# A change to a kernel

A Trainium2 kernel in raw Bass. Each change is traced through the code before it is run; then its result is given, and at the end why.

## The inputs

From the reference program:

~~~python
D_MODEL = 1024
BATCH = 1
SEQ = 256
DEPTH = 2
GRID_W = 64
CTX_LEN = 256
BLOCK = 128
ROPE_BASE = 10000.0
EPS = 1e-6
NEG_INF = -1e30
DA_HEADS = 4
DA_DIM = 32
DA_VDIM = 2 * DA_DIM
HY_WIDTH = 256
HY_SHORT = 3
HY_BANDS = 16
HY_EMB = 1 + 2 * HY_BANDS
HY_FF = 64
HY_SHIFT = 0.05
HY_FAST_DECAY = 0.3
HY_SLOW_DECAY = 1.5
HY_TARGET = 1e-2
WA_HEADS = 4
WA_KV_HEADS = 2
WA_GROUP = WA_HEADS // WA_KV_HEADS
WA_DIM = 64
WINDOW = 128
CF_WIDTH = 256
CF_TAPS = 31
N_BRANCH = 4
BRANCH_W = 256
N_GROUPS = 4
EXP_PER_GROUP = 4
N_EXPERTS = N_GROUPS * EXP_PER_GROUP
TOP_K = 2
D_EXPERT = 512
MOE_BLOCK = 256
OFF_A = 0
W_A = 4 * DA_HEADS * DA_DIM + DA_HEADS * DA_VDIM
OFF_B = OFF_A + W_A
W_B = 3 * HY_WIDTH
OFF_C = OFF_B + W_B
W_C = (WA_HEADS + 2 * WA_KV_HEADS) * WA_DIM
OFF_D = OFF_C + W_C
W_D = 2 * CF_WIDTH
OFF_G = OFF_D + W_D
D_IN = OFF_G + N_BRANCH * D_MODEL
kernel_name = 'hybrid_diffusion_trunk'
~~~

The reference program's inputs, by name, type and shape:

~~~text
x: float32 [1, 256, 1024]
c: float32 [1, 1024]
ctx: float32 [1, 256, 1024]
c_ctx: float32 [1024]
w_mod: float32 [2, 1024, 6144]
b_mod: float32 [2, 6144]
norm1_g: float32 [2, 1024]
norm2_g: float32 [2, 1024]
w_in: float32 [2, 1024, 6656]
b_gate: float32 [2, 4096]
da_qn: float32 [2, 32]
da_kn: float32 [2, 32]
da_lam: float32 [2, 4, 32]
da_subln: float32 [2, 64]
hy_conv_w: float32 [2, 3, 768]
hy_conv_b: float32 [2, 768]
hf_w1: float32 [2, 33, 64]
hf_b1: float32 [2, 64]
hf_w2: float32 [2, 64, 64]
hf_b2: float32 [2, 64]
hf_w3: float32 [2, 64, 64]
hf_b3: float32 [2, 64]
hf_w4: float32 [2, 64, 512]
hf_freq: float32 [2, 64]
hy_bias: float32 [2, 256]
wa_qn: float32 [2, 64]
wa_kn: float32 [2, 64]
wa_sink: float32 [2, 4]
cf_dw_w: float32 [2, 31, 256]
cf_dw_b: float32 [2, 256]
cf_ln_g: float32 [2, 256]
cf_ln_b: float32 [2, 256]
w_branch: float32 [2, 4, 256, 1024]
w_out: float32 [2, 1024, 1024]
w_rg: float32 [2, 1024, 4]
b_rg: float32 [2, 4]
w_re: float32 [2, 1024, 16]
b_re: float32 [2, 16]
w1: float32 [2, 16, 1024, 512]
w3: float32 [2, 16, 1024, 512]
w2: float32 [2, 16, 512, 1024]
~~~

## The kernel

This version passes the check below. Parts that the changes do not touch are left out, as marked.

~~~python
import math
from contextlib import ExitStack
import concourse.bass as bass
from concourse import mybir
import numpy as np
ALU = mybir.AluOpType
ACT = mybir.ActivationFunctionType
AX = mybir.AxisListType
F32 = mybir.dt.float32
I32 = mybir.dt.int32
U32 = mybir.dt.uint32
P = 128
D = 1024
KD = D // P
DEPTH = 2
SEQ = 256
TILES = 4
# ... lines 18 to 36 left out
R_QN, R_KN, R_WQ, R_WK, R_BR, R_SINK, R_LAM = 0, 32, 64, 128, 192, 212, 216
# ... lines 38 to 93 left out
    before = (i[:, None] < i[None]) / 256.0
# ... lines 95 to 102 left out
    at, off = {}, 0
    for n, a in parts.items():
        at[n] = (off, a.shape[1])
# ... lines 106 to 110 left out
def live(l):
    return TILES if l < DEPTH - 1 else 2
def with_side(l):
    return live(l) == TILES
def room(l):
    return HALF + (SIDE if with_side(l) else 0)
# ... lines 117 to 125 left out
MORE_MAX = max(more_blocks(l) for l in range(DEPTH)) * NE * P
HEADS_OF = {"A": (0, 1, 2, 3), "C": (0, 2, 1, 3)}
# ... lines 128 to 138 left out
def settled(groups):
    groups, i = list(groups), 1
    while i < len(groups):
        kinds = [g[0][1][0] for g in groups]
        if kinds[i] in ("yA", "yC") and kinds[i - 1] in ("pTA", "pTC"):
            j = i + 1
            while j < len(groups) and kinds[j] not in ("gate", "br", "pTA", "pTC", "yM"):
                j += 1
            if j < len(groups) and kinds[j] in ("gate", "br"):
                groups.insert(j, groups.pop(i))
                i = j
        i += 1
    return [s for g in groups for s in g]
def mod_steps(l, chunks):
    out = []
    for c in chunks:
        out += [("T", ("mod", l, c)), ("S", ("modrow", l, c))]
# ... lines 156 to 162 left out
def filter_groups(l):
    net = [[("T", ("hf", l, n)), ("V", ("hfarg", l, n)), ("S", ("hfsin", l, n))] for n in (1, 2, 3)]
# ... lines 165 to 168 left out
def norm_steps(l, n, tiles):
    out = [("S", ("sq", l, n, t)) for t in tiles]
    out += [("V", ("rstd", l, n, tiles[0], tiles[-1] + 1))]
    out += [("V", ("scale", l, n, t)) for t in tiles]
    return out
def modulated_half(l, n, half):
    out = [("V", ("modfin", l, n, half))]
    for k in range(4 * half, 4 * half + 4):
        out += [("T", ("hT", l, n, k)), ("V" if k % 2 else "S", ("hTout", l, n, k))]
# ... lines 178 to 183 stand in the diff
    pads = [("V", ("pads", l)), ("S", ("lamexp", l)), ("V", ("lam", l))]
    if l == 0:
        net, spectrum = filter_groups(l)
        first = [mod_steps(l, [c]) for c in range(4)]
        squares, normed = norm_steps(l, 1, range(TILES))[:TILES], norm_steps(l, 1, range(TILES))[TILES:]
        o = pads + net[0] + first[0][:2] + net[1] + first[0][2:] + squares[:2] + net[2] + squares[2:] + normed
        o += first[2][:2] + net[3] + first[2][2:] + modulated_half(l, 1, 0) + net[4]
        o += [("T", ("zD", l, 2))] + first[1][:2] + [("T", ("zD", l, 0))] + spectrum[0] + first[1][2:]
# ... lines 192 to 198 stand in the diff
    zc_ = [[("T", ("zC", l, t)), ("S", ("zCout", l, t))] for t in range(TILES)]
# ... lines 200 to 206 stand in the diff
    o += [("V", ("vx", l))] + row_of[4] + zc_[1] + col_of[4]
    for i in range(2):
        o += [("T", ("vxT", l, i)), ("S", ("vxTout", l, i))]
    o += cfconv[1, 1] + row_of[5] + zc_[2] + col_of[5] + dft[0] + dft[1] + row_of[6] + dft[2] + dft[3] + col_of[6]
# ... lines 211 to 215 left out
    def gate_groups(bi, first):
        out = []
        for j in range(KD):
# ... lines 219 to 225 left out
            o += [("T", ("zAq", l, t)), ("S", ("zAqout", l, t))]
        o += [("T", ("zAk", l, t)), ("S", ("zAkout", l, t)), ("P", ("sqA", l, t)), ("V", ("ssA", l, t))]
    o += [("V", ("rsA", l))]
# ... lines 229 to 235 stand in the diff
        groups, turn = [], []
        for i in range(len(units) + 2):
# ... lines 238 to 244 left out
            groups += [group] if group else []
            if i >= 2:
                t, h = units[i - 2]
                groups += turn[:1]
                turn = turn[1:]
                groups += [[("T", ("pT" + b, l, t, h)), ("S", ("pTout" + b, l, t, h))]]
                if h == 3 and b == "C":
                    groups += [[("T", ("yC", l, t)), ("S", ("yToutC", l, t))]]
                elif h == 3:
                    groups += [[("T", ("yA", l, t)), ("S", ("ysqA", l, t))]]
                    turn = [[("T", ("yM", l, t)), ("V", ("yrA", l, t))], [("T", ("yR", l, t)), ("V", ("ynA", l, t))]]
        return groups + turn
    ahead = []
    for c in range(4 if l + 1 < DEPTH else 0):
# ... lines 259 to 262 left out
    half = len(units) // 2
    turns = [g for g in prepared("C") if g[0][0] == "T"]
    ropes = [[("V", ("rsC", l))]] + [g for g in prepared("C") if g[0][0] == "V"]
    o += settled(spread(conformer[12:] + spread(gate_groups(1, False), ahead),
                        units[:half] + spread(units[half:], ropes) + turns))
    o += settled(spread(gate_groups(0, False), attention("C")))
    net, spectrum = filter_groups(l + 1) if l + 1 < DEPTH else ([], [])
    o += merge(gate_groups(2, False), net)
    o += gate_steps(l, (4, 5))
    for t in range(tt):
        for hf in range(2):
            o += [("T", ("wo", l, t, hf))]
            if t == hf == 0 and spectrum:
                o += spectrum[0]
            if t == tt - 1 and hf == 1:
                o += [("S", ("sq", l, 2, u)) for u in range(t)] + [("V", ("rstd", l, 2, 0, t))]
            o += [("V", ("xup", l, t, hf))]
    o += [g[0] for g in spectrum[1:]]
    o += [("V", ("scale", l, 2, t)) for t in range(tt - 1)]
    normed = norm_steps(l, 2, [tt - 1])
    o += normed[:1] + [g[1] for g in spectrum[1:]] + normed[1:] + modulated_steps(l, 2)
    o += [("T", ("lg", l)), ("S", ("lgrow", l)), ("T", ("lgT", l)), ("V", ("lgout", l)), ("V", ("picks", l))]
    for t in range(tt):
        for hf in range(2):
            o += [("T", ("hb", l, t, hf)), ("S", ("hbout", l, t, hf))]
# ... lines 288 to 290 left out
    if not with_side(l):
        o += [("V", ("firstrows", l))]
    o += [("T", ("list", l)), ("V", ("list", l))]
    if with_side(l):
        o += [("V", ("sideslots", l)), ("T", ("sidelist", l)), ("V", ("sidelist", l))]
    o += [("V", ("weights1", l)), ("S", ("rexp", l)), ("V", ("weights2", l))]
    if not with_side(l):
        o += [("V", ("weighted", l))]
    o += [("V", ("rows", l))]
    o += [("T", ("experts", l)), ("S", ("experts", l)), ("V", ("experts", l)), ("P", ("experts", l))]
    o += [("V", ("diag", l))] if with_side(l) else []
# ... lines 302 to 313 stand in the diff
    if kind == "mod":
        return [("wmod", l, rest[0])]
    if kind in ("zD", "zDrest", "zAq", "zAk", "zC"):
# ... lines 317 to 328 left out
ORDER = [("S", ("silu", 0))] + [s for l in range(DEPTH) for s in layer_order(l)]
# ... lines 330 to 332 left out
    last = {c: n for n in STEPS["T"] for c in chunks_of(n)}
# ... lines 334 to 338 left out
    held, places, before = [None] * RING, [], []
# ... lines 340 to 353 left out
def readers(name):
    kind, l, rest = name[0], name[1], name[2:]
    one = {"mod": ("S", "modrow"), "modT": ("V", "modcol"),
           "zB": ("S", "zBout"), "hf": ("V", "hfarg"), "hf4": ("V", "hfwin"), "fnorm": ("V", "fnorms"),
# ... lines 358 to 363 left out
           "mix": ("V", "mixgate"), "list": ("V", "list"), "sidelist": ("V", "sidelist")}
    if kind in one:
        e, k = one[kind]
        return [(e, (k, l, *rest))]
    if kind == "modB":
# ... lines 369 to 374 stand in the diff
        return [("S" if rest[0] >= 2 else "V", ("zDout", l, *rest))]
    if kind in ("sA", "sC"):
        return [("S", ("ex" + kind[1], l, *rest[:2]))]
# ... lines 378 to 381 left out
    bank, earlier, last_in, held, at = {}, {}, {}, set(), 0
# ... lines 383 to 388 left out
        while at in held:
            at = (at + 1) % BANKS
        bank[name], earlier[name] = at, last_in.get(at)
# ... lines 392 to 394 left out
        at = (at + 1) % BANKS
# ... lines 396 to 402 left out
    at = {s: i for i, s in enumerate(ORDER)}
# ... lines 404 to 407 left out
def build_trunk(nc, xin, ccol, const, cols, rows, hfw, wr, wmod, win, wbr, wout, w1, w3, w2, out):
    with ExitStack() as ctx:
# ... lines 410 to 414 left out
        hT = sb("hT", [P, KD, 512])
        con = sb("con", [P, NCONST])
        col = sb("col", [P, DEPTH, NC])
        row = sb("row", [P, NR * DEPTH])
        hw = sb("hw", [64, HF_COLS])
        wrt = sb("wrt", [P, DEPTH, KD, 32])
        cc = sb("cc", [P, KD * 32])
# ... lines 422 to 432 left out
        ct = gtmp[:, 0, 0:KD * 32]
        mr = sb("mr", [P, 2, 512])
        side_act, side_up_part = mr[0:HALF, 0, :], mr[0:HALF, 1, :]
        mod = sb("mod", [P, DEPTH, 6, KD, 2])
        modt = sb("modt", [P, 4, 2])
        amp = sb("amp", [P, KD, 2])
# ... lines 439 to 466 left out
        zb = part(m, 0, 2, 2, 258)
# ... lines 468 to 474 left out
        hf = part(m, 4096, 2, 512)
# ... lines 476 to 479 left out
        sq = part(m, 5120, 2, 512)
# ... lines 481 to 485 left out
        xgT = part(m, 3072, KD, P)
# ... lines 487 to 495 left out
        both = part(m, 7952, TILES + 2, NE)
# ... lines 497 to 525 left out
        ee = [part(n_, 0, 2, 512), part(n_, 1024, 2, 512), sq]
        pt = part(n_, 2048, 4, 512)
        diag = part(n_, 2048, 2 * TILES, P)
        scales = part(n_, 4608, TILES, P)
# ... lines 530 to 532 left out
        y2 = hT[:, :, :].rearrange("p k n -> p (k n)").rearrange("p (t d) -> p t d", t=4)
        xn = wide[:, :].rearrange("p (t d) -> p t d", t=4)
        acc = wide[:, :].rearrange("p (k n) -> p k n", k=KD)
        ps = ctx.enter_context(nc.psum_tensor("ps", [P, BANKS, 512], F32))
# ... lines 537 to 552 left out
        def bank(name):
            return ps[:, bank_of(name), :]
        tensor_done, vector_done, scalar_done, pool_done = (
            sem("tensor_done"), sem("vector_done"), sem("scalar_done"), sem("pool_done"))
# ... lines 557 to 569 left out
        list_scattered = [sem(f"list_scattered{l}") for l in range(DEPTH)]
# ... lines 571 to 612 left out
        more_landed = [sem(f"more_landed{l}") for l in range(DEPTH)]
        more_list = [sem(f"more_list{l}") for l in range(DEPTH)]
        more_index = [sem(f"more_index{l}") for l in range(DEPTH)]
        more_gathered = [sem(f"more_gathered{l}") for l in range(DEPTH)]
        more_tensor = [sem(f"more_tensor{l}") for l in range(DEPTH)]
        more_vector = [sem(f"more_vector{l}") for l in range(DEPTH)]
        more_scalar = [sem(f"more_scalar{l}") for l in range(DEPTH)]
        more_stored = [sem(f"more_stored{l}") for l in range(DEPTH)]
        more_weights = sem("more_weights")
        done_of = {"T": tensor_done, "V": vector_done, "S": scalar_done, "P": pool_done}
        def tensor(*name):
            return COUNT["T"][name]
        def vector(*name):
            return COUNT["V"][name]
        def scalar(*name):
            return COUNT["S"][name]
# ... lines 629 to 650 left out
        early_landed = {at: sem("early_%s_%d_landed" % at) for at in early}
# ... lines 652 to 674 left out
        def last_reader(w, l):
            if with_side(l):
# ... lines 677 to 680 left out
        def _(sp):
# ... lines 682 to 715 left out
            for i, (name, _) in enumerate(CHUNKS):
                if BEFORE[i] is not None:
                    old, last = CHUNKS[BEFORE[i]]
                    if old[0] in experts_weights:
                        counted = PAIRS if with_side(old[1]) else (old[1] + 1) * PAIRS
# ... lines 721 to 725 left out
                if name[0] in experts_weights:
# ... lines 727 to 730 left out
                    if name[0] == "w1":
                        sp.wait_ge(tensor_done, tensor("yC", l, live(l) - 1))
                        sp.dma_start(odd_at["w1"], w1[l, 1]).then_inc(odd_landed["w1"], 16)
                        if l:
                            load_early(("w3", 0), ("w3", 1, 0), "attention")
                            sp.wait_ge(tensor_done, tensor("br", l, 2, KD - 1))
# ... lines 737 to 740 left out
                    if l:
                        sp.wait_ge(scalar_done, scalar("sq", l, 2, live(l) - 1))
                        load_early(("w1", 1), ("w1", 1, 1), "norm")
                    sp.wait_ge(tensor_done, tensor("hb", l, live(l) - 1, 1))
                    if with_side(l):
                        sp.wait_ge(side_gathered, 16)
                    sp.dma_start(odd_at["w3"], w3[l, 1]).then_inc(odd_landed["w3"], 16)
                    if not with_side(l):
                        load_early(("w3", 1), ("w3", 1, 1), "router")
                    sp.wait_ge(h2_stored, 16 * (live(l) + l * live(0)))
                    if not with_side(l):
                        sp.wait_ge(tokens_turned, base + 1)
                    sp.dma_start(odd_at["w2"], w2[l, 1]).then_inc(odd_landed["w2"], 16)
                    if not with_side(l):
# ... lines 755 to 775 left out
                    with sp.If(count > room(l)):
                        sp.wait_ge(last_reader("w2", l), base + PAIRS)
                        with sp.Fori(0, more_blocks(l)) as b:
                            with sp.Fori(0, NE) as e:
# ... lines 780 to 783 left out
                                if with_side(l):
# ... lines 785 to 810 left out
            for t in range(2):
                for half in range(2):
                    at = slice(half * 512, half * 512 + 512)
                    sp.wait_ge(vector_done, vector("xhalf", DEPTH - 1, t, half))
# ... lines 815 to 817 left out
        def _(pe):
# ... lines 819 to 825 left out
            for n, name in enumerate(STEPS["T"]):
# ... lines 827 to 832 left out
                if kind == "mod":
                    (ch,) = rest
                    use(("wmod", l, ch))
                    if ("mod", l, ch) == ("mod", 0, 0):
                        pe.wait_ge(vector_done, COUNT["V"][("pads", 0)])
                    w = chunk3(("wmod", l, ch))
                    for k in range(KD):
                        g = 32 * (k % 4)
                        last = pe.matmul(b[g:g + 32, :], cc[:, 32 * k:32 * k + 32], w[:, k, :],
                                         start=(k < 4), stop=(k >= 4), skip_group_check=True)
# ... lines 843 to 848 left out
                elif kind == "modB":
                    ch, v = rest
                    pe.wait_ge(vector_done, vector("modcol", l, ch))
                    for k in range(4):
                        gate = mod[:, l, ch // 2, ch % 2 * 4 + k, v:v + 1]
                        last = pe.transpose(b[:, k * P:(k + 1) * P], gate.broadcast_to([P, P]), ident)
                    last.then_inc(tensor_done, 1)
                elif kind == "hT":
                    nn, k = rest
                    T = TILES if nn == 1 else live(l)
                    for t in range(T):
                        pe.wait_ge(vector_done, vector("scale", l, nn, t))
# ... lines 861 to 866 stand in the diff
                        cn = ("win", l, 6 + 2 * bi + j // 4)
                        jj = j % 4
                    elif kind in ("zD", "zDrest"):
                        cn, jj = ("win", l, 0), rest[0]
                    else:
                        cn, jj = ("win", l, 1 + rest[0] // 4), rest[0] % 4
                    use(cn)
# ... lines 874 to 881 stand in the diff
                    last.then_inc(tensor_done, 1)
                elif kind in ("zAq", "zAk", "zC"):
# ... lines 884 to 889 stand in the diff
                        last = pe.matmul(b[:, 0:wid], hT[:, k, t * P:(t + 1) * P], w[:, k, 0:wid],
                                         start=(k == 0), stop=(k == KD - 1))
                    last.then_inc(tensor_done, 1)
                elif kind == "hf":
# ... lines 894 to 917 left out
                elif kind == "fdft":
# ... lines 919 to 921 left out
                    for i in range(2):
                        last = pe.matmul(b[:, 0:256], dft_c[:, i, j * P:(j + 1) * P], sides[:, i, side:side + 256],
                                         start=(i == 0), stop=(i == 1), skip_group_check=True)
                    if j == 0:
                        for i in range(2):
                            last = pe.matmul(b[0:32, 256:512], dft_c[:, i, 2 * P:2 * P + 32], sides[:, i, 0:256],
                                             start=(i == 0), stop=(i == 1), skip_group_check=True)
                    last.then_inc(tensor_done, 1)
                elif kind in ("lnmean", "lnvar"):
                    if kind == "lnmean":
                        pe.wait_ge(vector_done, vector("cfconv", l, 1, 1))
# ... lines 933 to 980 left out
                elif kind == "qkTA":
                    (t,) = rest
                    pe.wait_ge(vector_done, vector("ropeA", l, t))
                    for j in range(0 if t < live(l) else 2, 4):
                        last = pe.transpose(b[:, j * P:(j + 1) * P], za[:, t, j * P:(j + 1) * P], ident)
# ... lines 986 to 992 stand in the diff
                    last.then_inc(tensor_done, 1)
                elif kind == "sA":
                    t, h, i = rest
# ... lines 996 to 1015 left out
                elif kind == "yA":
# ... lines 1017 to 1019 left out
                    for j in range(2):
                        for k in range(nk):
                            for half in range(2):
                                h = 2 * j + half
                                last = pe.matmul(b[half * 64:half * 64 + 64, j * P:(j + 1) * P],
                                                 za[:, k0 + k, 512 + h * 64:576 + h * 64], pt[:, h, k * P:(k + 1) * P],
                                                 start=(k == 0), stop=(k == nk - 1), skip_group_check=True)
                    last.then_inc(tensor_done, 1)
                elif kind == "yM":
                    (t,) = rest
                    pe.wait_ge(scalar_done, scalar("ysqA", l, t))
                    for j in range(2):
                        last = pe.matmul(b[:, 2 * j:2 * j + 2], ynq[:, j * P:(j + 1) * P], c("heads"), start=True, stop=True,
                                         skip_group_check=True)
# ... lines 1034 to 1040 left out
                elif kind == "yC":
# ... lines 1042 to 1044 left out
                    for j in range(2):
                        for k in range(nk):
                            for half in range(2):
                                last = pe.matmul(b[half * 64:half * 64 + 64, j * P:(j + 1) * P],
                                                 zc[:, k0 + k, 128 + j * 64:192 + j * 64],
                                                 pt[:, 2 * j + half, k * P:(k + 1) * P],
                                                 start=(k == 0), stop=(k == nk - 1), skip_group_check=True)
                    last.then_inc(tensor_done, 1)
                elif kind == "wo":
                    t, half = rest
                    use(("wout", l, half))
                    pe.wait_ge(pool_done, pool("gadd", l, 2, KD - 1))
                    w = chunk3(("wout", l, half))
                    for k in range(KD):
                        last = pe.matmul(b, acc[:, k, t * P:(t + 1) * P], w[:, k, :], start=(k == 0), stop=(k == KD - 1))
                    last.then_inc(tensor_done, 1)
                elif kind == "mix":
# ... lines 1062 to 1068 left out
                elif kind == "lg":
                    pe.wait_ge(router_landed, 16)
                    pe.wait_ge(scalar_done, scalar("hTout", l, 2, KD - 2))
                    pe.wait_ge(vector_done, vector("hTout", l, 2, KD - 1))
                    for k in range(KD):
                        g = 32 * (k % 4)
                        last = pe.matmul(b[g:g + 32, 0:W], wrt[:, l, k, :], hT[:, k, 0:W],
                                         start=(k < 4), stop=(k >= 4), skip_group_check=True)
# ... lines 1077 to 1082 left out
                elif kind == "hb":
                    t, half = rest
                    for j in range(4):
                        last = pe.transpose(b[:, j * P:(j + 1) * P], hT[:, 4 * half + j, t * P:(t + 1) * P], ident)
                    last.then_inc(tensor_done, 1)
                elif kind == "rank":
                    pe.wait_ge(vector_done, vector("picks", l))
                    T = live(l)
                    pe.matmul(b[:, 0:(T + 1) * NE], c("mean"), both[:, 0:T + 1, :], start=True, stop=False,
                              skip_group_check=True)
                    for q in range(2, T + 1):
                        pe.matmul(b[:, q * NE:(T + 1) * NE], c("mean"), both[:, 1:T + 2 - q, :], start=False, stop=False,
                                  skip_group_check=True)
                    last = pe.matmul(b[:, 0:(T + 1) * NE], c("before"), both[:, 1:T + 2, :], start=False, stop=True,
                                     skip_group_check=True)
# ... lines 1098 to 1113 left out
                elif kind == "experts":
# ... lines 1115 to 1118 left out
                    side = with_side(l)
# ... lines 1120 to 1138 left out
                    def of_pair(w, e):
                        if l:
                            return [home_slices((w, e, two)) for two in range(2)]
                        return slices(fourths(chunk((w, l))), KD), slices(fourths(odd_at[w]), KD)
                    def turn_tokens():
                        for k in range(KD):
                            last = pe.transpose(ps[:, k // 4, (k % 4) * P:(k % 4 + 1) * P], xg[:, k * P:(k + 1) * P], ident)
                        last.then_inc(tokens_turned, 1)
                    def turn_side():
                        for k in range(KD):
# ... lines 1149 to 1151 left out
                    def both_halves(bnk, left, even, odd):
                        n_k = len(even)
                        for k in range(n_k):
                            pe.matmul(ps[0:HALF, bnk, :], left[:, k, 0:HALF], even[k],
                                      start=(k == 0), stop=(k == n_k - 1), skip_group_check=True)
                            last = pe.matmul(ps[HALF:P, bnk, :], left[:, k, HALF:P], odd[k],
                                             start=(k == 0), stop=(k == n_k - 1), skip_group_check=True)
                        return last
                    def four_quarters(bnk, left, quarters):
                        for k in range(4):
                            for g, (weights, k0, rows_, cols_) in enumerate(quarters):
                                last = pe.matmul(ps[SIDE * g:SIDE * (g + 1), bnk, :], left[:, k0 + k, rows_:rows_ + SIDE],
                                                 weights[:, k0 + k, cols_], start=(k == 0), stop=(k == 3),
                                                 skip_group_check=True)
# ... lines 1166 to 1169 left out
                    def mix_block(first, last_, signal=True):
                        for t in range(live(l)):
                            for half in range(2):
                                last = pe.matmul(ps[:, 4 + 2 * t + half, :], mixing[:, t, :],
                                                 ysb[:, half * 512:(half + 1) * 512], start=first, stop=last_,
                                                 skip_group_check=True)
# ... lines 1176 to 1178 left out
                    def mix(e):
                        pe.wait_ge(mixing_ready, e + 1)
                        pe.wait_ge(y_low, base + e + 1)
                        pe.wait_ge(y_high, base + e + 1)
                        mix_block(e == 0, e == PAIRS - 1).then_inc(y_mixed, 1)
                    def gate_and_up(e):
# ... lines 1185 to 1193 left out
                        both_halves(2, xgT, *of_pair("w1", e)).then_inc(gate_done, 1)
                        if side:
                            pe.wait_ge(side_xT_ready, e + 1)
# ... lines 1197 to 1202 stand in the diff
                        both_halves(3, xgT, *of_pair("w3", e)).then_inc(up_done, 1)
                        if side:
                            if behind_first(l, e):
# ... lines 1206 to 1239 left out
                    def pair(e, more):
                        gate_and_up(e)
                        if more:
# ... lines 1243 to 1250 stand in the diff
                            turn_side()
                        down(e, more)
                    if side:
# ... lines 1254 to 1257 left out
                    else:
# ... lines 1259 to 1261 left out
                        for k in range(KD):
                            for t in range(live(l)):
                                last = pe.matmul(ps[:, k // 4, (k % 4) * P:(k % 4 + 1) * P], xn[:, t, k * P:(k + 1) * P],
                                                 first_rows[:, 0, t, :], start=(t == 0), stop=(t == live(l) - 1),
                                                 skip_group_check=True)
# ... lines 1267 to 1274 left out
                    pair(0, True)
                    count = assignments(pe, l)
                    for e in range(1, PAIRS):
                        pair(e, e < PAIRS - 1)
# ... lines 1279 to 1282 left out
                    else:
                        mix(PAIRS - 1)
                        pe.wait_ge(y_mixed, PAIRS)
                    with pe.If(count > room(l)):
                        with pe.Fori(0, more_blocks(l) * NE) as n_block:
                            pe.wait_ge(more_gathered[l], n_block * 16 + 16)
                            for k in range(KD):
# ... lines 1290 to 1293 left out
                            for w, bnk in ((wg, 2), (wu, 3)):
                                for k in range(KD):
                                    last = pe.matmul(ps[:, bnk, :], xgT[:, k, :], w[:, k, :], start=(k == 0), stop=(k == KD - 1))
# ... lines 1297 to 1317 left out
        def _(act):
            act.wait_ge(cond_landed, 16)
            for n, name in enumerate(STEPS["S"]):
# ... lines 1321 to 1324 left out
                if kind == "silu":
                    last = act.activation(ct, cc[:], ACT.Tanh, scale=0.5)
                    last.then_inc(scalar_done, 1)
                elif kind == "lamexp":
                    act.wait_ge(vector_done, vector("pads", l))
                    last = act.activation(lamt[:, 66:68], lamt[:, 64:66], ACT.Exp)
                    last.then_inc(scalar_done, 1)
                elif kind == "modrow":
                    act.wait_ge(tensor_done, tensor("mod", l, *rest))
                    last = act.activation(mr[:, rest[0] % 2, :], bank(("mod", l, *rest)), ACT.Copy)
# ... lines 1335 to 1339 left out
                elif kind == "sq":
# ... lines 1341 to 1345 left out
                    elif l:
                        act.wait_ge(vector_done, vector("xup2", l - 1, t))
# ... lines 1348 to 1351 left out
                elif kind == "hTout":
                    nn, k = rest
                    act.wait_ge(tensor_done, tensor("hT", l, *rest))
                    act.wait_ge(vector_done, vector("modfin", l, nn, k // 4))
                    for s in range(2 if nn == 1 else streams(l)):
# ... lines 1357 to 1362 stand in the diff
                    act.wait_ge(tensor_done, tensor(*projected(l, j)))
                    last = act.activation(thd[:, j - 2, 0:W], bank(("zD", l, j))[:, 0:W], ACT.Tanh, scale=0.5)
                    last.then_inc(scalar_done, 1)
                elif kind == "zBout":
                    (j,) = rest
                    act.wait_ge(tensor_done, tensor("zB", l, j))
                    act.wait_ge(vector_done, vector(*(("hyconv", l, j - 2) if j >= 2 else ("pads", l))))
                    last = act.activation(zb[:, j % 2, 0:streams(l), 1:257],
# ... lines 1371 to 1378 left out
                elif kind == "hfsq":
                    (i,) = rest
                    act.wait_ge(vector_done, vector("hfwin", l, i))
                    last = act.activation(hf2[:, i, :], hf[:, i, :], ACT.Square)
                    last.then_inc(scalar_done, 1)
                elif kind == "fdftout":
# ... lines 1385 to 1392 left out
                    if j == 2:
                        last.then_inc(no_sine, 1)
                        act.wait_ge(no_sine, l + 1)
                        last = act.activation(fs[0:1, 2, :], b[0:1, 0:256], ACT.Copy, scale=0.0)
# ... lines 1397 to 1401 left out
                elif kind == "lntanh":
                    act.wait_ge(vector_done, vector("lnv", l))
                    last = act.activation(thd[:, :, 0:W], cv[:, :, 0:W], ACT.Tanh, scale=0.5)
# ... lines 1405 to 1415 left out
                elif kind == "gtanh":
# ... lines 1417 to 1422 left out
                    last = act.activation(gth[:, g % 2, 0:W], bank(("gate", l, bi, j))[:, 0:W], ACT.Tanh,
                                          bias=hbg[:, bi * 8 + j:bi * 8 + j + 1], scale=0.5)
# ... lines 1425 to 1453 left out
                elif kind in ("exA", "exC"):
# ... lines 1455 to 1461 left out
                    for q in range(2 if kind == "exA" else 1):
                        last = act.activation(ee[unit % 3][:, q, 0:nk], bank(("s" + kind[2], l, t, h, q))[:, 0:nk], ACT.Exp,
                                              bias=nm[:, i, q:q + 1], scale=(32 if kind == "exA" else 64) ** -0.5,
                                              accum_out=sums[:, i, q:q + 1])
                    if kind == "exC":
                        last = act.activation(esk[:, i:i + 1], rowp(l, R_SINK + h, 1), ACT.Exp, bias=nm[:, i, 0:1])
# ... lines 1468 to 1512 left out
                elif kind == "experts":
                    base = l * PAIRS
                    side = with_side(l)
# ... lines 1516 to 1523 left out
                    def tanh(e):
# ... lines 1525 to 1527 left out
                        act.activation(eth, ps[:, 2, :], ACT.Tanh, scale=0.5).then_inc(tanh_ready, 1)
                    def side_parts(e):
# ... lines 1530 to 1534 left out
                        act.activation(side_act, side_gate, ACT.Tanh, scale=0.5).then_inc(side_tanh, 1)
# ... lines 1536 to 1559 left out
                    def pair(e, more):
# ... lines 1561 to 1575 left out
                    with act.If(count > room(l)):
                        with act.Fori(0, more_blocks(l) * NE) as n_block:
                            act.wait_ge(more_tensor[l], n_block * (4 if side else 5) + 2)
                            act.activation(eth, ps[:, 2, :], ACT.Tanh, scale=0.5).then_inc(more_scalar[l], 1)
# ... lines 1580 to 1583 left out
        def _(gp):
            gm = [s for s in STEPS["V"] if s[0] == "gmul"]
            gp.wait_ge(vector_done, vector("pads", 0))
# ... lines 1587 to 1700 left out
        def _(v):
# ... lines 1702 to 1760 left out
            for n, name in enumerate(STEPS["V"]):
# ... lines 1762 to 1766 left out
                if kind == "pads":
# ... lines 1768 to 1790 left out
                elif kind == "modcol":
# ... lines 1792 to 1797 left out
                    last = v.tensor_tensor(mod[:, l, ch // 2, k0:k0 + 4, :], modt[:], bm, ALU.add)
# ... lines 1799 to 1804 left out
                elif kind == "modfin":
# ... lines 1806 to 1808 left out
                    last = v.scalar_tensor_tensor(out=amp[:, ks, :], in0=mod[:, l, 3 * nn - 2, ks, :], scalar=1.0, in1=g,
                                                  op0=ALU.add, op1=ALU.mult)
                    last.then_inc(vector_done, 1)
                elif kind == "rstd":
                    nn, t0, t1 = rest
                    v.wait_ge(scalar_done, scalar("sq", l, nn, t1 - 1))
                    link(v.tensor_scalar(small[:, 1, t0:t1], ss[:, t0:t1], 1.0 / D, EPS, ALU.mult, ALU.add))
                    last = rsqrt(small[:, 0, t0:t1], small[:, 1, t0:t1], small[:, 2, t0:t1], True)
                    last.then_inc(vector_done, 1)
                elif kind == "scale":
# ... lines 1819 to 1824 stand in the diff
                    for s in range(2 if nn == 1 else streams(l)):
                        h = slice(256 * s, 256 * s + 256)
                        last = v.tensor_scalar(hT[:, k, h], bank(("hT", l, *rest))[:, h], amp[:, k, s:s + 1],
                                               mod[:, l, 3 * nn - 3, k, s:s + 1], ALU.mult, ALU.add)
# ... lines 1829 to 1838 left out
                elif kind == "hyconv":
# ... lines 1840 to 1844 left out
                    link(v.tensor_scalar(o, zb[:, j % 2, 0:ns, 0:256], w(0), col[:, l, C_HYB + j:C_HYB + j + 1],
                                         ALU.mult, ALU.add))
                    link(v.scalar_tensor_tensor(out=o, in0=zb[:, j % 2, 0:ns, 1:257], scalar=w(1), in1=o,
                                                op0=ALU.mult, op1=ALU.add))
                    last = v.scalar_tensor_tensor(out=o, in0=zb[:, j % 2, 0:ns, 2:258], scalar=w(2), in1=o,
# ... lines 1850 to 1856 left out
                elif kind == "cfconv":
# ... lines 1858 to 1871 left out
                elif kind == "hfarg":
                    (i,) = rest
                    v.wait_ge(tensor_done, tensor("hf", l, i))
                    a, kk = hfarg[0:64, :], hfk[0:64, :]
                    link(v.tensor_scalar(a, bank(("hf", l, i))[0:64, 0:256], col[0:64, l, C_HF + i - 1:C_HF + i],
# ... lines 1877 to 1883 left out
                elif kind == "hfwin":
# ... lines 1885 to 1887 left out
                    last = v.tensor_tensor(hf[:, i, :], bank(("hf4", l, i)), win_c[:, i, :], ALU.mult)
                    last.then_inc(vector_done, 1)
                elif kind == "fnorms":
# ... lines 1891 to 1893 left out
                    for i in range(2):
                        v.tensor_tensor(sides[:, i, 0:256], hf[:, i, 0:256], hf[:, i, 256:512], ALU.add)
                        last = v.tensor_tensor(sides[:, i, 256:512], hf[:, i, 0:256], hf[:, i, 256:512], ALU.subtract)
# ... lines 1897 to 1917 left out
                elif kind == "spec":
# ... lines 1919 to 1923 left out
                    for f in range(2):
                        A, B, C = (fs[:, q, :].unsqueeze(1).broadcast_to([P, ns, 256]) for q in (f, 2 + f, 1 if f else 4))
# ... lines 1926 to 1929 left out
                        link(v.tensor_tensor(us_, us_, C, ALU.mult))
# ... lines 1931 to 1958 left out
                elif kind == "ssA":
# ... lines 1960 to 1962 left out
                    last = v.tensor_reduce(ssa[:, t, lo // 32:16], sq[:, t % 2, lo:512].rearrange("p (g d) -> p g d", d=32),
                                           AX.X, ALU.add)
                    last.then_inc(vector_done, 1)
                elif kind == "ssC":
                    (t,) = rest
                    v.wait_ge(pool_done, pool("sqC", l, t))
                    last = v.tensor_reduce(ssc[:, t, 0:2], sq[:, t % 2, 0:128].rearrange("p (g d) -> p g d", d=64), AX.X, ALU.add)
                    if t < tt:
                        last = v.tensor_reduce(ssc[:, t, 2:6], sq[:, t % 2, 256:512].rearrange("p (g d) -> p g d", d=64),
                                               AX.X, ALU.add)
                    last.then_inc(vector_done, 1)
                elif kind in ("rsA", "rsC"):
                    v.wait_ge(const_landed, 16)
                    s_, r_, k = (ssa, rsa, 64) if kind == "rsA" else (ssc, rsc, 24)
                    f = lambda a: a[:].rearrange("p t g -> p (t g)")
                    link(v.tensor_scalar(small[:, 1, 0:k], f(s_), 1.0 / (32 if kind == "rsA" else 64), EPS, ALU.mult, ALU.add))
                    last = rsqrt(f(r_), small[:, 1, 0:k], small[:, 2, 0:k], True)
                    last.then_inc(vector_done, 1)
                elif kind == "ropeA":
                    (t,) = rest
                    ps_ = ([(0, 256, 0, R_QN)] if t < tt else []) + [(256, 512, 8, R_KN)]
# ... lines 1984 to 1991 stand in the diff
                    t, h = rest
                    i = unit_of("A", t, h) % 2
                    nk = (4 if t < 2 else 2) * P
# ... lines 1995 to 1999 left out
                elif kind == "mxC":
                    t, h = rest
                    i = unit_of("C", t, h) % 2
# ... lines 2003 to 2024 left out
                elif kind == "pC":
                    t, h = rest
                    i = unit_of("C", t, h) % 2
                    v.wait_ge(scalar_done, scalar("exC", l, t, h))
                    E = ee[unit_of("C", t, h) % 3][:, 0, 0:(4 if t < 2 else 2) * P]
# ... lines 2030 to 2154 left out
                elif kind == "rows":
# ... lines 2156 to 2168 left out
                    ends = [(HALF, SIDE, SIDE_AT - HALF)] if with_side(l) else []
# ... lines 2170 to 2180 left out
                elif kind == "experts":
# ... lines 2182 to 2240 left out
                    def pair(e, more):
# ... lines 2242 to 2310 left out
                elif kind == "mixgate":
                    t, half = rest
                    if with_side(l):
                        v.wait_ge(tensor_done, tensor("mix", l, t, half))
# ... lines 2315 to 2340 left out
    I = {k: _np.asarray(v) for k, v in inputs.items()}
# ... lines 2342 to 2425 left out
~~~

## The check

Each version is built for the chip and then run in the instruction-level simulator with its race detector on. The run must end, and the outputs must be finite and agree with the reference within bounds. A version can fail by a data race, a semaphore race, a deadlock, NaN or inf, wrong values, a read of memory that it has not written, or a refusal by the build. The simulator fills memory that was never written with NaN and refuses most reads of bytes that still belong to an earlier tile. The race detector takes semaphore waits and drains, with what follows from them, as order. Queue order serves between TensorE's matmuls and transposes, except in the row-tile case below; on another engine it does not order a compute instruction's write after an earlier compute instruction's read, whatever the distance. It also counts as data races, when nothing orders them, two engines on one PSUM bank and 32-partition quadrant, reads included; two matmuls from different row tiles of one tiling mode into one bank and quadrant; and two Pool instructions in which different Q7 cores both read or both write the same 16 partitions, the cores being counted from each operand's start partition. A wait on an engine's compute instruction covers its earlier compute instructions. Most reads of SBUF or PSUM bytes last written under another tensor's name are refused, padding included.

## Change 1, to the kernel above

~~~diff
--- before.py
+++ after.py
@@ -178,6 +178,22 @@
     return out
 def modulated_steps(l, n):
     return modulated_half(l, n, 0) + modulated_half(l, n, 1)
+def turned_pairs(l, s):
+    return [[("T", ("hTpair", l, k, s)), ("S", ("hTone", l, 2 * k, s)), ("V", ("hTone", l, 2 * k + 1, s))]
+            for k in range(KD // 2)]
+def boundary_steps(l):
+    mixes = [[("T", ("mix", l, t, hf)), ("V", ("mixgate", l, t, hf))] for t in range(TILES) for hf in range(2)]
+    o = mixes[0] + mixes[1] + [("V", ("xup2", l, 0)), ("S", ("sq", l + 1, 1, 0))]
+    o += mixes[2] + mixes[3] + [("V", ("xup2", l, 1)), ("S", ("sq", l + 1, 1, 1))]
+    o += mixes[4] + [g[0] for g in mixes[5:]]
+    o += [("V", ("modfin", l + 1, 1, half)) for half in range(2)] + [("V", ("rstd", l + 1, 1, 0, 2))]
+    o += [("V", ("scale", l + 1, 1, t)) for t in range(2)]
+    for pair, mix in zip(turned_pairs(l + 1, 0), mixes[5:] + [[]]):
+        o += mix[1:] + pair
+    return o + [("V", ("xup2", l, t)) for t in (2, 3)] + [("S", ("sq", l + 1, 1, t)) for t in (2, 3)]
+def context_steps(l):
+    o = [("V", ("rstd", l, 1, 2, 4))] + [("V", ("scale", l, 1, t)) for t in (2, 3)]
+    return o + [g for pair in turned_pairs(l, 1) for g in pair]
 def layer_order(l):
     tt = live(l)
     mods = [mod_steps(l, [c]) for c in range(4, 12)]
@@ -192,7 +208,7 @@
         o += [("T", ("zD", l, 3))] + first[3][:2] + spectrum[1] + [("T", ("zD", l, 1))] + spectrum[2] + first[3][2:]
         o += modulated_half(l, 1, 1) + spectrum[3] + spectrum[4]
     else:
-        o = norm_steps(l, 1, range(TILES)) + modulated_steps(l, 1) + pads
+        o = pads
         mods[:2] = [], []
     zd = {j: [("T", ("zD" if l else "zDrest", l, j)), ("S" if j >= 2 else "V", ("zDout", l, j))] for j in range(4)}
     zb = [[("T", ("zB", l, j)), ("S", ("zBout", l, j))] for j in range(6)]
@@ -200,7 +216,7 @@
     hyconv = [[("V", ("hyconv", l, j))] for j in range(6)]
     cfconv = {(j, h): [("V", ("cfconv", l, j, h))] for j in range(2) for h in range(2)}
     dft = [[("T", ("dft", l, f)), ("S", ("dftout", l, f))] for f in range(4)]
-    o += zd[2] + zd[0] + zd[3] + zd[1] + zb[0] + cfconv[0, 0] + zb[1] + hyconv[0] + hyconv[1]
+    o += zd[2] + zd[0] + zd[3] + zd[1] + (context_steps(l) if l else []) + zb[0] + cfconv[0, 0] + zb[1] + hyconv[0] + hyconv[1]
     row_of, col_of = [g[:2] for g in mods], [g[2:] for g in mods]
     o += row_of[0] + zb[2] + col_of[0] + cfconv[0, 1] + zb[3] + row_of[1] + hyconv[2] + hyconv[3] + zb[4] + col_of[1]
     o += row_of[2] + zb[5] + col_of[2] + cfconv[1, 0] + row_of[3] + zc_[0] + col_of[3] + hyconv[4] + hyconv[5]
@@ -229,7 +245,11 @@
     projections = [[("P", ("sqC", l, t)), ("V", ("ssC", l, t))] for t in range(TILES)]
     def prepared(b):
         groups = [[("V", ("rope" + b, l, t))] for t in range(TILES)]
+        if b == "C":
+            groups = [[("V", ("ropeC", l, t, k))] for t in range(TILES) for k in range(2 if t < tt else 1)]
         turns = [[("T", ("qkT" + b, l, t)), ("S", ("qkTout" + b, l, t))] for t in range(TILES)]
+        if b == "C":
+            return groups + turns
         return groups[:2] + [g for t in range(TILES - 2) for g in (groups[t + 2], turns[t])] + turns[-2:]
     def attention(b):
         units = [(t, h) for t in range(tt) for h in HEADS_OF[b]]
@@ -302,12 +322,12 @@
     if l + 1 < DEPTH:
         one, two = mod_steps(l + 1, [4]), mod_steps(l + 1, [5])
         o += one[:2] + two[:2] + one[2:] + two[2:]
+    if l + 1 < DEPTH:
+        return o + boundary_steps(l)
     for t in range(tt):
         for hf in range(2):
-            o += [("T", ("mix", l, t, hf))] if with_side(l) else []
             o += [("V", ("mixgate", l, t, hf))]
-            o += [] if with_side(l) else [("V", ("xhalf", l, t, hf))]
-        o += [("V", ("xup2", l, t))] if with_side(l) else []
+            o += [("V", ("xhalf", l, t, hf))]
     return o
 def chunks_of(name):
     kind, l, rest = name[0], name[1], name[2:]
@@ -369,6 +389,9 @@
         return [(spreader(rest[0]), ("modgate", l, *rest))]
     if kind == "yA":
         return [("S", ("ysqA", l, *rest))]
+    if kind == "hTpair":
+        k, s_ = rest
+        return [("S", ("hTone", l, 2 * k, s_)), ("V", ("hTone", l, 2 * k + 1, s_))]
     if kind == "hT":
         return [("V" if rest[1] % 2 else "S", ("hTout", l, *rest))]
     if kind in ("zD", "zDrest"):
@@ -861,6 +884,16 @@
                         last = pe.matmul(b[:, t * P:(t + 1) * P], x[:, t, k * P:(k + 1) * P], scales[:, t, :],
                                          start=True, stop=True, skip_group_check=True)
                     last.then_inc(tensor_done, 1)
+                elif kind == "hTpair":
+                    k2, s_ = rest
+                    for half in range(2):
+                        k = 2 * k2 + half
+                        for t in (2 * s_, 2 * s_ + 1):
+                            pe.wait_ge(vector_done, vector("scale", l, 1, t))
+                            at = half * 256 + (t % 2) * P
+                            last = pe.matmul(b[:, at:at + P], x[:, t, k * P:(k + 1) * P], scales[:, t, :],
+                                             start=True, stop=True, skip_group_check=True)
+                    last.then_inc(tensor_done, 1)
                 elif kind in ("zD", "zDrest", "zB", "gate"):
                     if kind == "gate":
                         bi, j = rest
@@ -874,8 +907,12 @@
                     cols_ = 256 if cn[2] == 2 else 512
                     w = chunk(cn)[:, 0:KD * cols_].rearrange("p (k n) -> p k n", k=KD)
                     k0, k1 = (4 if kind == "zDrest" else 0), (4 if kind == "zD" and l == 0 else KD)
-                    pe.wait_ge(scalar_done, scalar("hTout", l, 1, k1 - 2))
-                    pe.wait_ge(vector_done, vector("hTout", l, 1, k1 - 1))
+                    if l:
+                        pe.wait_ge(scalar_done, scalar("hTone", l, k1 - 2, 0))
+                        pe.wait_ge(vector_done, vector("hTone", l, k1 - 1, 0))
+                    else:
+                        pe.wait_ge(scalar_done, scalar("hTout", l, 1, k1 - 2))
+                        pe.wait_ge(vector_done, vector("hTout", l, 1, k1 - 1))
                     for k in range(k0, k1):
                         last = pe.matmul(b[:, 0:W], w[:, k, jj * P:(jj + 1) * P], hT[:, k, 0:W],
                                          start=(k == 0), stop=(k == KD - 1))
@@ -884,6 +921,9 @@
                     (t,) = rest
                     cn = ("win", l, {"zAq": 3, "zAk": 4, "zC": 5}[kind])
                     use(cn)
+                    if l and t >= 2:
+                        pe.wait_ge(scalar_done, scalar("hTone", l, KD - 2, 1))
+                        pe.wait_ge(vector_done, vector("hTone", l, KD - 1, 1))
                     wid = 256 if kind == "zAq" or (kind == "zC" and t >= live(l)) else 512
                     w = chunk(cn)[:, 0:KD * (256 if kind == "zAq" else 512)].rearrange("p (k n) -> p k n", k=KD)
                     for k in range(KD):
@@ -986,7 +1026,7 @@
                     last.then_inc(tensor_done, 1)
                 elif kind == "qkTC":
                     (t,) = rest
-                    pe.wait_ge(vector_done, vector("ropeC", l, t))
+                    pe.wait_ge(vector_done, vector("ropeC", l, t, 1 if t < live(l) else 0))
                     for j in range(3 if t < live(l) else 1):
                         at = 0 if j == 0 else 256 + (j - 1) * P
                         last = pe.transpose(b[:, j * P:(j + 1) * P], zc[:, t, at:at + P], ident)
@@ -1197,6 +1237,8 @@
                             if behind_first(l, e):
                                 pe.wait_ge(side_y_ready, e)
                             four_quarters(7, side_xT, split_k(wg, wg2)).then_inc(side_gate_done, 1)
+                        if not side and e:
+                            mix(e - 1)
                         weights_landed("w3", e)
                         if not side:
                             pe.wait_ge(y_high, base + e)
@@ -1243,8 +1285,6 @@
                             pe.wait_ge(tokens_gathered, e * 16 + 16 * (base + (2 if side else 1)))
                             turn_tokens()
                         turn_u(e)
-                        if not side and e:
-                            mix(e - 1)
                         if side and more:
                             pe.wait_ge(side_gathered, e * 16 + 32)
                             pe.wait_ge(side_gate_sum, e + 1)
@@ -1357,6 +1397,14 @@
                         h = slice(256 * s, 256 * s + 256)
                         last = act.activation(hT[:, k, h], bank(("hT", l, *rest))[:, h], ACT.Identity,
                                               bias=mod[:, l, 3 * nn - 3, k, s:s + 1], scale=amp[:, k, s:s + 1])
+                    last.then_inc(scalar_done, 1)
+                elif kind == "hTone":
+                    k, s_ = rest
+                    act.wait_ge(tensor_done, tensor("hTpair", l, k // 2, s_))
+                    act.wait_ge(vector_done, vector("modfin", l, 1, k // 4))
+                    last = act.activation(hT[:, k, 256 * s_:256 * s_ + 256],
+                                          bank(("hTpair", l, k // 2, s_))[:, k % 2 * 256:k % 2 * 256 + 256], ACT.Identity,
+                                          bias=mod[:, l, 0, k, s_:s_ + 1], scale=amp[:, k, s_:s_ + 1])
                     last.then_inc(scalar_done, 1)
                 elif kind == "zDout":
                     (j,) = rest
@@ -1819,6 +1867,13 @@
                     nn, t = rest
                     last = v.tensor_scalar(scales[:, t, :], ident, small[:, 0, t:t + 1], None, ALU.mult)
                     last.then_inc(vector_done, 1)
+                elif kind == "hTone":
+                    k, s_ = rest
+                    v.wait_ge(tensor_done, tensor("hTpair", l, k // 2, s_))
+                    last = v.tensor_scalar(hT[:, k, 256 * s_:256 * s_ + 256],
+                                           bank(("hTpair", l, k // 2, s_))[:, k % 2 * 256:k % 2 * 256 + 256],
+                                           amp[:, k, s_:s_ + 1], mod[:, l, 0, k, s_:s_ + 1], ALU.mult, ALU.add)
+                    last.then_inc(vector_done, 1)
                 elif kind == "hTout":
                     nn, k = rest
                     v.wait_ge(tensor_done, tensor("hT", l, *rest))
@@ -1984,8 +2039,8 @@
                     last = rope(za, rsa, l, t, ps_, 32, "cosa", "sina")
                     last.then_inc(vector_done, 1)
                 elif kind == "ropeC":
-                    (t,) = rest
-                    ps_ = [(0, 128, 0, R_WK)] + ([(256, 512, 2, R_WQ)] if t < tt else [])
+                    t, k = rest
+                    ps_ = [((0, 128, 0, R_WK), (256, 512, 2, R_WQ))[k]]
                     last = rope(zc, rsc, l, t, ps_, 64, "cosc", "sinc")
                     last.then_inc(vector_done, 1)
                 elif kind == "mxA":
~~~

### Trace

1. Hunks in diff order.
 - Helpers `turned_pairs`, `boundary_steps`, `context_steps`: new steps `hTpair` (T) and `hTone` (S, V), and a new order at the layer boundary for `mix`, `mixgate`, `xup2`, `sq`, `modfin`, `rstd`, `scale`.
 - `layer_order`, l=1: the opening norm is dropped, and the context half goes after `zd`.
 - `prepared("C")`: `ropeC` splits into key (k=0) and query (k=1) steps.
 - Tail: `mix`/`mixgate`/`xup2` of layer 0 now come from `boundary_steps`.
 - `readers`: `hTpair` is read by S (even k) and V (odd k).
 - PE `hTpair`: one bank, four 128-column matmuls.
 - `zD`/`zB`/`gate` wait on `hTone(.., 0)` for l=1; `zAk`/`zC` with t≥2 wait on `hTone(.., 1)`.
 - `qkTC` waits on the last `ropeC` part.
 - `mix(e - 1)` moves from after `turn_u(e)` to between gate and up, without side.
 - S and V `hTone` bodies write `hT[:, k, 256*s:256*s+256]`; the V `ropeC` body takes k.

2. `ropeC`. For l=1, tt=2. Tiles 0 and 1 give (t,0),(t,1); tiles 2 and 3 give (t,0). The body picks `(0,128,0,R_WK)` or `(256,512,2,R_WQ)`. `qkTC` waits on index 1 when `t < live(l)`, else 0, and both names exist. V is the producer, and a wait on the later part covers the earlier. In `attention("C")`, `ropes` filters V groups and `turns` filters T groups, so no step is lost or doubled. The use closes.

3. `hTpair` bank. half=0 writes columns 0..255 and half=1 writes 256..511, tiles 2s and 2s+1 each at `(t % 2) * P`. That is 512 fp32, one 2 KiB bank. Each matmul has `start=True`, and nothing accumulates, so the clearing of bits that the Trainium skill's PSUM page describes costs no data. Could S and V read this bank together? S reads columns 0:256 for even k and V reads 256:512 for odd k, on all four quadrants, and both wait on `tensor("hTpair", l, k//2, s)`. The PSUM page says that two engines on one bank and quadrant collide even on disjoint columns and reads against reads. Is there an order between them? The V body waits on the tensor and on no scalar count; the S body waits on the tensor and on `modfin`, which precedes on V. No line in either body orders the two reads.

4. Test of that for k2=0, s=0. V's queue: `mixgate(0,2,1)`, then `hTone(1,1,0)`, which waits for the pair. S's queue: `hTone(1,0,0)`, which waits for the same pair. Both are released by the same PE increment. Lines 1321 to 1324 and 1762 to 1766 at each loop's head are left out; a generic bank wait that orders two readers of one bank could stand there, and the plural return of `readers` shows that several readers of a bank are a known case. `sA`-type names each give one reader in the printed lines. The printed lines alone leave the two reads unordered; the hidden heads could close them.

5. Buffer `hT` at the boundary. `y2 = hT[:, :, :].rearrange("p k n -> p (k n)").rearrange("p (t d) -> p t d", t=4)`. `hT` is [P, 8, 512], so `y2[:, t, :]` is hT rows k=2t and 2t+1. Before the change layer 1's norm followed all of layer 0's `xup2`. Now `boundary_steps` gives V this tail: `mixgate(2,1)`, pair 0 (k=0,1), `mixgate(3,0)`, pair 1 (k=2,3), `mixgate(3,1)`, pair 2 (k=4,5), pair 3 (k=6,7), then `xup2(2)`, `xup2(3)`.

6. Does a value of layer 0 still live in `hT` then? If `mixgate` leaves its product in `y2[:, t, half]` for `xup2` to add, tile 2 lies in k=4,5 and tile 3 in k=6,7. Pair 2 writes `hT[:, 4, 0:256]` (S) and `hT[:, 5, 0:256]` (V), the places of y2[2] columns 0..255 and 512..767, before `xup2(2)`. Pair 3 does the same to y2[3]. S's `hTone(1,4,0)` waits on `hTpair(1,2,0)` and `modfin`; V's `xup2(0,2)` is later in V's queue, with no visible wait of S on it. That is an unordered write against a read, and lost data too. Tiles 0 and 1 are safe: `xup2(0,0)` and `xup2(0,1)` precede `scale`, for which PE waits. The bodies of `mixgate` and `xup2` (2315 to 2340) are left out, so the role of `y2` rests on its name, its (t, d) shape and the pairing of the steps.

7. `modfin(l+1)` moved ahead: it rewrites `amp`, last read by layer 0's norm-2 `hTout`, whose `hT` went through `hb` before the experts. Those reads are long waited through. Closed.

8. `rstd(1,1,0,2)` and `rstd(1,1,2,4)`: each waits on `sq` of t1-1, which follows the `xup2` of its tile. `scales` occupies 4608..5119 of its arena and `diag` 2048..3071, so late `mix` reads are not touched by `scale`. Closed.

9. Projections. `zD`, `zB` and `gate` read `hT[:, k, 0:W]`, W=256 for two live tiles, written by the s=0 steps; the waits on k=6 (S) and k=7 (V) cover all earlier ones. The context steps write 256:512, disjoint, and `zAk`/`zC` for t≥2 wait on s=1. Closed.

10. `mix(e - 1)` earlier: it waits `mixing_ready >= e`, `y_low >= base+e` and `y_high >= base+e`. The up half already waited `y_high` at base+e. The mix writes banks 4 to 7 for two tiles; gate and up use 2 and 3. Could V raise `mixing_ready` only after the up of pair e? V's `pair` is left out, so no cycle can be traced. Pair 1 asks 1 and the last asks PAIRS-1, counts that the earlier place also asked for.

11. Weighing. Ropes, projections, norms and mix order close on printed lines. Two places stay open, both at the boundary. The s=0 turns of k=4..7 fall on `y2` of tiles 2 and 3 ahead of `xup2`, and S and V read one bank of a pair with no order of their own. Either, if it is real, is an unordered access by two engines, met before the damaged values could reach the comparison. The forecast is a data race, moderated by the unseen loop heads and `xup2` body.

Verdict before the run: it fails with a data race (chance of passing: 36 in 100).

### Result

The version failed with a data race.

~~~text
PsumBankConflict: PSUM bank conflict (core 0): Activation READ(ps) and the earlier DVE READ(ps) both use PSUM bank 5, partitions 0-31, and nothing orders them: the earlier instruction is DVE instruction #921 and engine Activation is only synchronized with DVE instructions through #919.
Prior Instruction I-10003 : DVE TensorScalarPtr wait:S[tensor_done]>=315 out=[dt.float32@hT_set+512:[[4096, 128], [1, 256]]] in=[dt.float32@ps_set+2816:[[4096, 128], [1, 256]], dt.float32@amp_set+2:[[16, 128], [1, 1]], dt.float32@mod_set+98:[[192, 128], [1, 1]]] op0=AluOpType.mult reverse0=False op1=AluOpType.add reverse1=False apply_transpose=False is_tensor_scalar_addr=False is_scalar_tensor_tensor=False is_tensor_tensor_scan=False negate_second_output=False  update:S[vector_done]++1
Current Instruction I-6841 : ACT Activation wait:S[vector_done]>=231 out=[dt.float32@hT_set:[[4096, 128], [1, 256]]] in=[dt.float32@ps_set+2560:[[4096, 128], [1, 256]], dt.float32@mod_set+96:[[192, 128], [1, 1]], dt.float32@amp_set:[[16, 128], [1, 1]], 0] func=ActivationFunctionType.Identity  update:S[scalar_done]++1
~~~

## Trying a fix

Steps 3 and 4 found it: ACT's `hTone` for k=0 (`ps_set+2560`) and DVE's for k=1 (`ps_set+2816`) read bank 5 unordered; ACT knows DVE through #919, not #921. V must wait for S. Step 6's likely `y2` overlap is mended too, by earlier `xup2` steps and a wait.

~~~diff
--- before.py
+++ after.py
@@ -189,7 +189,7 @@
     o += [("V", ("modfin", l + 1, 1, half)) for half in range(2)] + [("V", ("rstd", l + 1, 1, 0, 2))]
     o += [("V", ("scale", l + 1, 1, t)) for t in range(2)]
-    for pair, mix in zip(turned_pairs(l + 1, 0), mixes[5:] + [[]]):
-        o += mix[1:] + pair
-    return o + [("V", ("xup2", l, t)) for t in (2, 3)] + [("S", ("sq", l + 1, 1, t)) for t in (2, 3)]
+    for t, (pair, mix) in enumerate(zip(turned_pairs(l + 1, 0), mixes[5:] + [[]])):
+        o += mix[1:] + ([("V", ("xup2", l, t))] if t >= 2 else []) + pair
+    return o + [("S", ("sq", l + 1, 1, t)) for t in (2, 3)]
 def context_steps(l):
     o = [("V", ("rstd", l, 1, 2, 4))] + [("V", ("scale", l, 1, t)) for t in (2, 3)]
@@ -1403,4 +1403,5 @@
                     act.wait_ge(tensor_done, tensor("hTpair", l, k // 2, s_))
                     act.wait_ge(vector_done, vector("modfin", l, 1, k // 4))
+                    act.wait_ge(vector_done, vector("xup2", l - 1, k // 2))
                     last = act.activation(hT[:, k, 256 * s_:256 * s_ + 256],
                                           bank(("hTpair", l, k // 2, s_))[:, k % 2 * 256:k % 2 * 256 + 256], ACT.Identity,
@@ -1871,4 +1872,5 @@
                     k, s_ = rest
                     v.wait_ge(tensor_done, tensor("hTpair", l, k // 2, s_))
+                    v.wait_ge(scalar_done, scalar("hTone", l, k - 1, s_))
                     last = v.tensor_scalar(hT[:, k, 256 * s_:256 * s_ + 256],
                                            bank(("hTpair", l, k // 2, s_))[:, k % 2 * 256:k % 2 * 256 + 256],
~~~

Each pair's bank is now read by S, then by V. `xup2` of tiles 2 and 3 precedes the pair that writes rows 2t and 2t+1 of `hT`, and S waits for it. Every new wait names a step earlier in `ORDER`, so no cycle is expected. The left-out `xup2` body and bank reuse, or a fault in the moved `mix` that the stop at bank 5 hid, could still fail it. A pass is somewhat more likely than not. Chance of passing: 66 in 100.

The patched version passed the check.

The run confirms that the wait on `scalar("hTone", l, k - 1, s_)` orders the two reads and that the earlier `xup2` closes no cycle; the patched version was not run on a chip. It cures the bank conflict and gives up the overlap of the two reads. The `xup2` move and S's wait on it rest on a guess at left-out bodies and were not tested alone, so the run does not show whether they are needed. For tiles 0 and 1, and for the context half, the wait adds no order: there `xup2` already precedes the `scale` steps for which the pair's matmuls wait.

## Why change 1 failed

The rule that decides is bank × quadrant, as the message and the Trainium skill's PSUM page have it: reads count, and disjoint columns do not help. Before the change each `hT` bank had one reader, S or V by `rest[1] % 2`, so no order between the engines was needed.

A chip could be harmed wherever the two reads overlap in time: the page measured ScalarE reads against VectorE reads raising `PSUM_COLLISION` and mostly returning wrong data (this kernel not run there).

The trace in hindsight. Steps 3 and 4 decided it: step 3 had the shared bank and step 4 the one PE increment that releases both readers. The left-out loop heads that steps 4 and 11 allowed for did not order them.

Step 2 misplaces `ropes` and `turns`, which stand in `layer_order` after `attention` has ended.

Step 6 rested on the name `y2` and left-out bodies. The patched version reorders `xup2` as well, so its pass does not show whether that overlap was real. Step 10's open doubt about the moved `mix(e - 1)` is settled for the simulator by the same pass. Step 11 was wrong to say that the mix order closes on printed lines and that only two places stay open: step 10 had left it open, because V's `pair` is not printed.

To carry over. When several results are packed into one PSUM bank, list which engine accesses each part and in which quadrants. Two engines released by the same matmul can collide wherever they share a bank and quadrant, even when both only read and their columns are disjoint. Order the two accesses, or give them different banks or different quadrants.
